# A change to a kernel

A Trainium2 kernel in Tile for eight cores. Each change is traced through the code before it is run; then its result is given, and at the end why.

## The inputs

From the reference program:

~~~python
D_MODEL = 1024
BATCH = 1
SEQ = 512
DEPTH = 1
N_META = 16
CHUNK = 64
PAD = CHUNK - N_META
M_HEADS = 4
R_HEADS = 4
HEAD_DIM = D_MODEL // (M_HEADS + R_HEADS)
M_WIDTH = M_HEADS * HEAD_DIM
R_WIDTH = R_HEADS * HEAD_DIM
MIX_WIDTH = M_WIDTH + R_WIDTH
PROJ_WIDTH = 4 * M_WIDTH + 4 * R_WIDTH + 2 * M_HEADS
PEER_HEADS = 8
PEER_KEYS = 128
PEER_EXPERTS = PEER_KEYS * PEER_KEYS
PEER_TOPK = 16
PEER_QDIM = 256
PEER_TOKEN_BLOCK = 256
ROPE_BASE = 10000.0
EPS = 1e-6
kernel_name = "hymba_mlstm_retnet_peer_block"
F32 = jnp.float32
_drawn_inputs = setup_float32
def setup_float32(seed: int = 0) -> dict:
    key = jax.random.key(0)
    ks = jax.random.split(key, 16)
    nrm = jax.random.normal
    x = nrm(ks[0], (BATCH, SEQ, D_MODEL), F32)
    meta_tokens = nrm(ks[1], (N_META, D_MODEL), F32)
    norm1_w = 1.0 + 0.01 * nrm(ks[2], (DEPTH, D_MODEL), F32)
    w_in = nrm(ks[3], (DEPTH, D_MODEL, PROJ_WIDTH), F32) * D_MODEL ** -0.5
    i_bias = 0.1 * nrm(ks[4], (DEPTH, M_HEADS), F32)
    f_bias = jnp.linspace(3.0, 6.0, M_HEADS, dtype=F32)[None, :] + 0.01 * nrm(ks[5], (DEPTH, M_HEADS), F32)
    gate_bias = jnp.concatenate([i_bias, f_bias], axis=-1)
    m_norm_w = 1.0 + 0.01 * nrm(ks[6], (DEPTH, M_WIDTH), F32)
    r_norm_w = 1.0 + 0.01 * nrm(ks[7], (DEPTH, R_WIDTH), F32)
    w_out = nrm(ks[8], (DEPTH, MIX_WIDTH, D_MODEL), F32) * MIX_WIDTH ** -0.5
    norm2_w = 1.0 + 0.01 * nrm(ks[9], (DEPTH, D_MODEL), F32)
    peer_w_query = nrm(ks[10], (DEPTH, D_MODEL, PEER_HEADS * PEER_QDIM), F32) * D_MODEL ** -0.5
    peer_sub_keys = nrm(ks[11], (DEPTH, 2, PEER_KEYS, PEER_QDIM // 2), F32) * (PEER_QDIM // 2) ** -0.5
    peer_w_down = nrm(ks[12], (DEPTH, PEER_EXPERTS, D_MODEL), F32) * D_MODEL ** -0.5
    peer_w_up = nrm(ks[13], (DEPTH, PEER_EXPERTS, D_MODEL), F32) * PEER_HEADS ** -0.5
    final_norm_w = 1.0 + 0.01 * nrm(ks[14], (D_MODEL,), F32)
    return {"x": x, "meta_tokens": meta_tokens, "norm1_w": norm1_w, "w_in": w_in,
            "gate_bias": gate_bias, "m_norm_w": m_norm_w, "r_norm_w": r_norm_w, "w_out": w_out,
            "norm2_w": norm2_w, "peer_w_query": peer_w_query, "peer_sub_keys": peer_sub_keys,
            "peer_w_down": peer_w_down, "peer_w_up": peer_w_up, "final_norm_w": final_norm_w}
def setup_float32(seed=0):
    import zlib
    import numpy as np
    out = dict(_drawn_inputs(seed))
    spreads = {}
    factors = {'m_norm_w': 23.843, 'r_norm_w': 41.726, 'norm2_w': 21.29, 'final_norm_w': 33.123}
    for name, (base, spread) in spreads.items():
        noise = np.random.default_rng([zlib.crc32(name.encode()), seed]).standard_normal(out[name].shape)
        drawn = base * np.exp(spread * noise) if base else spread * noise
        out[name] = __import__('jax').numpy.asarray(drawn.astype(out[name].dtype))
    for name, factor in factors.items():
        out[name] = (out[name] * factor).astype(out[name].dtype)
    return out
def setup_inputs():
    return {k: jnp.asarray(v).astype(jnp.bfloat16) for k, v in setup_float32(0).items()}
~~~

## The kernel

This version passes the check below. Parts that the changes do not touch are left out, as marked.

~~~python
import contextlib
import numpy as np
from concourse import mybir
import concourse.bass as bass
F32 = mybir.dt.float32
BF = mybir.dt.bfloat16
FH = mybir.dt.float16
U32 = mybir.dt.uint32
I32 = mybir.dt.int32
ALU = mybir.AluOpType
AF = mybir.ActivationFunctionType
AX = mybir.AxisListType
# ... lines 13 to 21 left out
def bc(ap, axis, n):
    shape = list(ap.shape)
    shape[axis] = n
    return ap.broadcast_to(shape)
def _cand_segments():
    segs, off = [], 0
    for k1 in range(8):
        n = 16 // (k1 + 1)
        segs.append((off, k1, n))
        off += n
    return segs, off, off + 8
def _tables():
# ... lines 34 to 38 left out
    rope = np.zeros((2, 128, 2, 528), np.float16)
    rope[0, :, 0] = 1.0
    rope[1, :, 0] = cs
    rope[1, :, 1] = sn
    core = np.zeros((8, 128, 16), np.float32)
# ... lines 44 to 52 left out
    code = np.zeros(ncand, np.int32)
    for off, k1, n in segs:
        code[off:off + n] = k1 * 16 + np.arange(n)
    code[o8:o8 + 8] = (np.arange(8) + 8) * 16
    return rope, core, np.ascontiguousarray(np.broadcast_to(code[None, :], (128, ncand)))
def kernel(tc, ins, outs):
    nc = tc.nc
    out = outs[0]
    V, S, G, T = nc.vector, nc.scalar, nc.gpsimd, nc.tensor
    segs, o8, NC = _cand_segments()
    rope_np, core_np, code_np = _tables()
    d_rope = nc.inline_tensor(rope_np, name="rope_tab")
    d_core = nc.inline_tensor(core_np, name="core_tab")
    d_code = nc.inline_tensor(code_np, name="code_tab")
    pid = nc.sync.partition_id()
    m4 = pid & 4
    mix = m4 >> 2
    hd = pid & 3
# ... lines 71 to 80 stand in the diff
    def after(inst, other):
# ... lines 82 to 87 stand in the diff
        cst["cc"] = cst["cm"].__enter__()
        cst["n"] = 0
    def closed():
        cst["cm"].__exit__(None, None, None)
    def a2a(dst, src, pat, form):
        cc = cst["cc"]
        r = cc.sems[cst["n"]]
        cst["n"] += 1
        inc = cc.remote_dma_broadcast_einops(dst, src, remote_sem=r, **{form: pat})
        cc.wait_inc(r, inc, acquire=[dst])
    wdT = P0.tile([128, 8, 2048], BF, name="wdT")
    wu = P0.tile([128, 16, 1024], BF, name="wu")
    xall = [P0.tile([128, 8, 8, 32], FH, name="xall%d" % i) for i in range(2)]
    ysend = [P0.tile([128, 8, 32], FH, name="ysend%d" % i) for i in range(2)]
    yrecv = [P0.tile([128, 8, 32], FH, name="yrecv%d" % i) for i in range(2)]
    act = P0.tile([128, 2, 16, 256], BF, name="act")
    q16 = P0.tile([128, 2, 2, 256], FH, name="q16")
    wq = P0.tile([128, 8, 256], BF, name="wq")
    keysT = P0.tile([128, 1, 256], BF, name="keysT")
    coreT = P0.tile([128, 16], F32, name="coreT")
    ident32 = P0.tile([128, 128], F32, name="ident32")
    tri32 = P0.tile([128, 128], F32, name="tri32")
    ones32 = P0.tile([128, 128], F32, name="ones32")
    nmask = P0.tile([128, 128], F32, name="nmask")
    ident16 = P0.tile([128, 128], FH, name="ident16")
    perm16 = P0.tile([128, 128], FH, name="perm16")
    identb = P0.tile([128, 128], BF, name="identb")
    iok = P0.tile([128, 16, 16], FH, name="iok")
    ion = P0.tile([128, 128], I32, name="ion")
    code = P0.tile([128, NC], I32, name="code")
    h2 = [P0.tile([128, 8, 32], F32, name="h2_%d" % i) for i in range(2)]
    wrow = P0.tile([24, 128], BF, name="wrow")
    wvf = P0.tile([128, 3, 8], F32, name="wvf")
    onesb = P0.tile([128, 128], BF, name="onesb")
    isM = coreT[:, 0:1]
    isR = coreT[:, 1:2]
    V.memset(onesb[:], 1.0)
    epst = P0.tile([128, 1], F32, name="epst")
    V.memset(epst[:], EPS)
    V.memset(ones32[:], 1.0)
    G.affine_select(ident32[:], ones32[:], [[-1, 128]], ALU.is_equal, 0.0, base=0, channel_multiplier=1)
    G.affine_select(tri32[:], ones32[:], [[1, 128]], ALU.is_ge, 0.0, base=0, channel_multiplier=-1)
    G.tensor_scalar(nmask[:], tri32[:], -1.0e4, 1.0e4, ALU.mult, ALU.add)
    G.tensor_copy(ident16[:], ident32[:])
    G.tensor_copy(identb[:], ident32[:])
    G.tensor_copy(perm16[:, 0:64], ident32[:, 64:128])
    G.tensor_copy(perm16[:, 64:128], ident32[:, 0:64])
    warm = P0.tile([128, 512], BF, name="warm")
    V.memset(warm[:], 0.0)
    wbk = wps.tile([128, 512], F32, name="wbk")
    def heat(n, w=None, m=None):
        w = warm[:, 0:128] if w is None else w
        m = warm[:] if m is None else m
        for _ in range(n):
            hm = T.matmul(wbk[:, 0:m.shape[-1]], w, m, start=True, stop=True)
        return hm
    heat(24)
    P1 = tc.alloc_tile_pool(name="mixer", bufs=1)
    wo = P1.tile([128, 8, 1024], BF, name="wo")
    xmine = P1.tile([32, 2, 1024], BF, name="xmine")
    xT = P1.tile([128, 8, 528], BF, name="xT")
    w1 = P1.tile([128, 8], BF, name="w1")
    wg = P1.tile([128, 8, 8], BF, name="wg")
    wsrc = ins["w_in"][0].rearrange("(k p) c -> p k c", p=128)
    wbase = m4 * 512 + hd * 128
    nc.sync.dma_start_transpose(out=xT[:, :, 0:16], in_=ins["meta_tokens"][:, :])
    nc.sync.dma_start_transpose(out=xT[:, :, 16:528], in_=ins["x"][0])
    gb = P1.tile([128, 8], BF, name="gb")
    nc.scalar.dma_start(out=w1[:], in_=ins["norm1_w"][0].rearrange("(k p) -> p k", p=128))
    nc.scalar.dma_start(out=gb[:], in_=bc(ins["gate_bias"][0:1, :], 0, 128))
    nc.scalar.dma_start(out=wg[:], in_=wsrc[:, :, 4096:4104])
    wosrc = ins["w_out"][0].rearrange("(h p) d -> p h d", p=128)
    nc.scalar.dma_start(out=wo[:, :, 0:256], in_=wosrc[:, :, 0:256])
    S.preload_act_table_set("natural_log_exp_and_others")
    win = P1.tile([128, 8, 514], BF, name="win")
    rope = P1.tile([128, 2, 528], FH, name="rope")
    def load_win(q):
        nc.sync.dma_start(out=win[:, :, 128 * q:128 * q + 128], in_=wsrc[:, :, bass.ds(wbase + 512 * q, 128)])
    nc.sync.dma_start(out=coreT[:], in_=d_core[bass.ds(pid, 1), :, :].rearrange("o p f -> p (o f)"))
    load_win(0)
    load_win(1)
    nc.sync.dma_start(out=rope[:], in_=d_rope[bass.ds(mix, 1), :, :, :].rearrange("o p a f -> p (o a) f"))
    load_win(2)
    load_win(3)
    nw2 = P1.tile([128, 2, 128], BF, name="nw2")
# ... lines 173 to 190 stand in the diff
    for k in range(8):
        if k in (2, 6):
            G.tensor_tensor(sq[:, k, :], xT[:, k, :], xT[:, k, :], ALU.mult)
        else:
            S.activation(sq[:, k, :], xT[:, k, :], AF.Square)
        xo = V.tensor_scalar(xw[:, k, :], xT[:, k, :], wvf[:, 0, k:k + 1], None, ALU.mult)
    g4 = P1.tile([128, 8, 2, 4], F32, name="g4")
    g4o = V.tensor_tensor(g4[:], wg[:].rearrange("p k (a h) -> p k a h", a=2),
                    bc(bc(coreT[:, 8:12].unsqueeze(1).unsqueeze(1), 1, 8), 2, 2), ALU.mult)
    with nc.allow_low_precision(reason="selection of one bf16 weight"):
        V.tensor_reduce(win[:, :, 512:514], g4[:], AX.X, ALU.add)
    after(g4o, xo)
    gbs = P1.tile([128, 2, 4], F32, name="gbs")
    V.tensor_tensor(gbs[:], gb[:].rearrange("p (a h) -> p a h", a=2),
                    bc(coreT[:, 8:12].unsqueeze(1), 1, 2), ALU.mult)
    gbias = P1.tile([128, 2], F32, name="gbias")
    V.tensor_reduce(gbias[:], gbs[:], AX.X, ALU.add)
    for k in (0, 2):
        hmm = heat(3, m=xw[:, k, 0:512])
    G.iota(iok[:], [[1, 16], [0, 16]], base=0, channel_multiplier=0, allow_small_or_imprecise_dtypes=True)
    G.iota(ion[:], [[1, 128]], base=0, channel_multiplier=0)
    def tk(c):
        return (0, 16) if c == 0 else (16 + 128 * (c - 1), 128)
    ssb = bank([128, 18])
    ssum = P1.tile([128, 5], F32, name="ssum")
    V.memset(ssum[:], 1024.0)
    for c in range(5):
        o, n = tk(c)
        for k in range(8):
            smm = T.matmul(ssb[:n, c:c + 1], sq[:, k, o:o + n], onesb[:, 0:1], start=k == 0, stop=k == 7)
            if k == 0:
                after(smm, hmm)
# ... lines 223 to 225 left out
        return P1.tile([128, w], F32, name=name)
    lrs, rstd = sm("lrs"), sm("rstd")
    S.activation(lrs[:], ssum[:], AF.Ln, scale=1.0 / 1024, bias=epst[:])
    S.activation(rstd[:], lrs[:], AF.Exp, scale=-0.5)
    qT = P1.tile([128, 512], FH, name="qT")
    kT = P1.tile([128, 528], FH, name="kT")
    qr = P1.tile([128, 512], FH, name="qr")
    kr = P1.tile([128, 528], FH, name="kr")
    qb = bank([128, 512])
    for k in range(8):
        qmm = T.matmul(qb[:], win[:, k, 0:128], xw[:, k, 16:528], start=k == 0, stop=k == 7)
        if k == 0:
            after(qmm, smm)
    graw = P1.tile([128, 5, 2], F32, name="graw")
    V.memset(graw[:], 0.0)
    for c in range(5):
        o, n = tk(c)
        for k in range(8):
            gmm = T.matmul(ssb[:n, 8 + 2 * c:10 + 2 * c], xw[:, k, o:o + n], win[:, k, 512:514], start=k == 0, stop=k == 7)
            if k == 0:
                after(gmm, qmm)
    V.tensor_copy(graw[:, 1:5, :], ssb[:, 10:18].rearrange("p (c a) -> p c a", a=2))
    V.tensor_copy(graw[:16, 0, :], ssb[:16, 8:10])
    kmb = bank([128, 16])
    for k in range(8):
        kmm = T.matmul(kmb[:], win[:, k, 128:256], xw[:, k, 0:16], start=k == 0, stop=k == 7)
        if k == 0:
            after(kmm, gmm)
    kb = bank([128, 512])
    for k in range(8):
        T.matmul(kb[:], win[:, k, 128:256], xw[:, k, 16:528], start=k == 0, stop=k == 7)
    zeros = P1.tile([128, 128], F32, name="zeros")
    G.memset(zeros[:], 0.0)
    gi, ff, e1, lf, lfm = sm("gi"), sm("ff"), sm("e1"), sm("lf"), sm("lfm")
    pre, FF, u = sm("pre"), sm("FF"), sm("u")
    V.tensor_tensor(ff[:], graw[:, :, 1], rstd[:], ALU.mult)
    V.tensor_scalar(ff[:], ff[:], gbias[:, 1:2], None, ALU.add)
    V.tensor_single_scalar(e1[:], ff[:], -80.0, ALU.max)
    S.activation(e1[:], e1[:], AF.Exp, scale=-1.0)
    e1ln = S.activation(e1[:], e1[:], AF.Ln, bias=1.0)
    V.tensor_tensor(gi[:], graw[:, :, 0], rstd[:], ALU.mult)
    V.tensor_scalar(gi[:], gi[:], gbias[:, 0:1], isM, ALU.add, ALU.mult)
    V.scalar_tensor_tensor(lf[:], e1[:], -1.0, ff[:], ALU.mult, ALU.min)
    V.scalar_tensor_tensor(lf[:], lf[:], isM, coreT[:, 2:7], ALU.mult, ALU.add)
    V.memset(lfm[:], 0.0)
    V.tensor_copy(lfm[:16, 0:1], lf[:16, 0:1])
    V.tensor_copy(lfm[:, 1:5], lf[:, 1:5])
    V.tensor_tensor_scan(pre[:], lfm[:], zeros[:, 0:5], 0.0, ALU.add, ALU.add)
    V.tensor_tensor(pre[:], pre[:], lfm[:], ALU.subtract)
    fb = bank([128, 8])
    T.matmul(fb[:, 0:5], tri32[:], lfm[:], start=True, stop=False)
    fmm = T.matmul(fb[:, 0:5], ones32[:], pre[:], start=False, stop=True)
    uu = V.tensor_tensor(u[:], gi[:], fb[:, 0:5], ALU.subtract)
    dg = P1.tile([128, 5, 128], F32, name="dg")
    Mb = P1.tile([128, 512], F32, name="Mb")
# ... lines 281 to 288 stand in the diff
            if c == 0:
                T.matmul(ubm[:], ones32[:16, :], dg[:16, 0, 0:16], start=True, stop=True)
                V.tensor_reduce(m0[:], ubm[:], AX.X, ALU.max)
                V.tensor_single_scalar(m0[:], m0[:], 0.0, ALU.max)
# ... lines 293 to 318 stand in the diff
                          reason="gate chain first")
    kmc = V.tensor_copy(kr[:, 0:16], kmb[:])
    after(kmc, uu)
    rotate(qT, qr, 0, 256, 16)
    rotate(kT, kr, 0, 16, 0)
    rotate(kT, kr, 16, 272, 0)
    vt = P1.tile([128, 5, 129], FH, name="vt")
    on = P1.tile([128, 4, 128], F32, name="on")
    th = P1.tile([128, 4, 128], F32, name="th")
# ... lines 328 to 342 stand in the diff
    post = P1.tile([128, 4, 128], F32, name="post")
    V.tensor_scalar(nwr[:], nw2[:, 1, :], isR, None, ALU.mult)
    V.tensor_scalar(nwb[:], nw2[:, 0, :], isM, None, ALU.mult)
    onw = P1.tile([128, 4, 128], F32, name="onw")
    mcol, emr = sm("mcol", 4), sm("emr", 4)
# ... lines 348 to 373 stand in the diff
    hh = P1.tile([128, 4, 128], F32, name="hh")
    den, dneg = sm("den", 4), sm("dneg", 4)
    bst = P1.tile([128, 4, 6], F32, name="bst")
    mv = P1.tile([128, 4, 2], F32, name="mv")
# ... lines 378 to 515 stand in the diff
            for k in range(8):
                mm(b[:], wq[:, k, 128 * p:128 * p + 128], xall[hf][:, :, k, :], start=k == 0, stop=k == 7)
            S.copy(q16[:, hf, p, :].rearrange("p (g r t) -> p r g t", g=2, r=8), b[:].rearrange("p r (g t) -> p r g t", g=2))
        fence()
    def down(hf, *es_):
        for e in es_:
            b = bank([128, 2, 256], tag="dn")
            for i in range(2):
                for k in range(8):
                    mm(b[:, i, :].rearrange("p (r f) -> p r f", r=8), wdT[:, k, 128 * (e + i):128 * (e + i) + 128],
                             xall[hf][:, :, k, :], start=k == 0, stop=k == 7)
# ... lines 527 to 541 stand in the diff
                mm(b[:, i, p, :], q16[:, hf, p, 128 * i:128 * i + 128], keysT[:, 0, 128 * p:128 * p + 128], start=True, stop=True)
        op = V.scalar_tensor_tensor(scp[:].rearrange("p t a n -> p (t a) n"),
                               b[:].rearrange("p t a n -> p (t a) n").bitcast(I32), -128,
# ... lines 545 to 550 stand in the diff
        scr = [rp.tile([128, 128], F32, name="scr%d" % i) for i in range(4)]
        for t in range(2):
            for p in range(2):
                vm_ = V.max(s16[:, t, p, 0:8], scf[:, t, p, :])
                if gate is not None and t + p == 2:
                    after(vm_, gate)
        for t in range(2):
            for p in range(2):
                V.match_replace(scr[2 * t + p][:], s16[:, t, p, 0:8], scf[:, t, p, :], -3.0e38)
        for t in range(2):
            for p in range(2):
                V.max(s16[:, t, p, 8:16], scr[2 * t + p][:])
        ii = rp.tile([128, 2, 2, 16], I32, name="ii")
        ih = rp.tile([128, 2, 2, 16], FH, name="ih")
        cand = rp.tile([128, 2, NC], F32, name="cand")
        for off, k1, n in segs:
            V.tensor_tensor(cand[:, :, off:off + n], bc(s16[:, :, 0, k1:k1 + 1], 2, n), s16[:, :, 1, 0:n], ALU.add)
        V.tensor_tensor(cand[:, :, o8:o8 + 8], s16[:, :, 0, 8:16], bc(s16[:, :, 1, 0:1], 2, 8), ALU.add)
        V.tensor_single_scalar(ii[:], s16[:].bitcast(I32), 127, ALU.bitwise_and)
        V.tensor_copy(ih[:], ii[:])
        ci = cand[:].bitcast(I32)
        V.scalar_tensor_tensor(ci, ci, -256, bc(code[:].unsqueeze(1), 1, 2), ALU.bitwise_and, ALU.bitwise_or)
        top = rp.tile([128, 2, 16], F32, name="top")
        scr2 = [rp.tile([128, NC], F32, name="scrb%d" % i) for i in range(2)]
# ... lines 575 to 580 left out
        kk = rp.tile([128, 2, 2, 16], I32, name="kk")
        kf = rp.tile([128, 2, 2, 16], FH, name="kf")
        ti = top[:].bitcast(I32)
# ... lines 584 to 586 left out
        ex = rp.tile([128, 2, 16], F32, name="ex")
        zz = rp.tile([128, 2], F32, name="zz")
        V.tensor_tensor(ex[:], top[:], bc(top[:, :, 0:1], 2, 16), ALU.subtract)
        xe = S.activation(ex[:], ex[:], AF.Exp)
        for o in behind:
            after(xe, o)
        trip = rp.tile([128, 3, 2, 16], FH, name="trip")
        eq = rp.tile([128, 2, 2, 16, 16], FH, name="eq")
        for a in range(2):
            V.tensor_tensor(eq[:, a], bc(kf[:, a].unsqueeze(2), 2, 16), bc(iok[:].unsqueeze(1), 1, 2), ALU.is_equal)
        for a in range(2):
            V.tensor_tensor(eq[:, a], eq[:, a], bc(ih[:, :, a, :].unsqueeze(3), 3, 16), ALU.mult)
        with nc.allow_low_precision(reason="sum of one nonzero small integer"):
            for a in range(2):
                V.tensor_reduce(trip[:, a], eq[:, a].rearrange("p t k s -> p t s k"), AX.X, ALU.add)
        V.tensor_reduce(zz[:], ex[:], AX.X, ALU.add)
        V.reciprocal(zz[:], zz[:])
        V.tensor_tensor(trip[:, 2], ex[:], bc(zz[:].unsqueeze(2), 2, 16), ALU.mult)
        return trip
    def rout_send(trip, hold=False):
        rsend = rp.tile([16, 8, 3, 32], FH, name="rsend")
        rrecv = rrecvs[0 if hold else 1]
        for a in range(3):
            b = bank([16, 2, 8, 16], FH)
            for t in range(2):
                tp(b[:, t].rearrange("p r f -> p (r f)"), trip[:, a, t, :], ident16[:])
            rs_ = S.copy(rsend[:, :, a, :].rearrange("p r (t f) -> p r t f", t=2), b[:].rearrange("p t r f -> p r t f"))
        fence()
        if hold:
            G.tensor_copy(rrecv[:, 0, 0:2], wdT[:, 0, 1024:2048:512])
            opened(4, rrecvs[0][:], rrecvs[1][:], grecv[:])
        a2a(rrecv[:], rsend[:], "R p S a f -> S (R p) a f", "rearrange")
        return rrecv, rs_
    def onehot(rrecv, g, gate=None):
        A = ohp.tile([128, 128, 16], FH, name="A")
        B = ohp.tile([128, 128, 16], FH, name="B")
        ts = slice(16 * g, 16 * g + 16)
        op = V.tensor_tensor(A[:], iot[:], bc(rrecv[:, 0, ts].unsqueeze(1), 1, 128), ALU.is_equal)
        V.tensor_tensor(B[:], iot[:], bc(rrecv[:, 1, ts].unsqueeze(1), 1, 128), ALU.is_equal)
        V.tensor_tensor(B[:], B[:], bc(rrecv[:, 2, ts].unsqueeze(1), 1, 128), ALU.mult)
        if gate is not None:
            after(op, gate)
        return A, B
    def gate_tile(hf, g, AB):
        gs2 = gsend[:, hf].rearrange("p s i t -> p (s i) t")
        A, B = AB
        for q in range(4):
            b = bank([128, 4, 128])
            for i in range(4):
                mm(b[:, i, :], B[:, :, 4 * q + i], A[:, :, 4 * q + i], start=True, stop=True)
            last = S.copy(gs2[:, :, 16 * g + 4 * q:16 * g + 4 * q + 4], b[:].rearrange("p t i -> p i t"))
        fence()
        return last
    def gate_send(hf):
        a2a(grecv[:, hf], gsend[:, hf], "R p S i f -> S p R i f", "rearrange")
    wusrc = ins["peer_w_up"][0].rearrange("(e p) d -> p e d", p=128)
    def load_wu(lo, hi, src):
        g = V.tensor_copy(wu[:, lo:hi, 0:1].rearrange("p a b -> p (a b)"), src)
        for i in range(lo, hi, 2):
            nc.sync.dma_start(out=wu[:, i:i + 2, :], in_=wusrc[:, i:i + 2, :])
        return g
# ... lines 648 to 663 stand in the diff
    g4_ = down(1, 2, 4)
# ... lines 665 to 671 stand in the diff
    gate_tile(0, 0, oh)
    oh = onehot(r0, 1)
# ... lines 674 to 680 stand in the diff
    oh = onehot(r1, 1)
    glu = down(1, 12, 14)
    glast = gate_tile(1, 1, oh)
    gate_send(1)
    closed()
    acc = P2.tile([128, 2, 8, 32], F32, name="acc")
    s2f = P2.tile([128, 2, 8, 32], BF, name="s2f")
    hwf = P2.tile([128, 2, 8, 32], F32, name="hwf")
    for hf in range(2):
        for e in range(16):
            a4 = act[:, hf, e].rearrange("p (r f) -> p r f", r=8)
            V.tensor_tensor(a4, a4, grecv[:, hf, :, e, :], ALU.mult)
    def up(hf, ds, tag="bk"):
        b = bank([128, len(ds), 256], tag=tag)
        fence()
        for i, d in enumerate(ds):
            for e in range(16):
                mm(b[:, i, :], wu[:, e, 128 * d:128 * d + 128], act[:, hf, e, :], start=e == 0, stop=e == 15)
        return b
    rcvs = {}
    for hf, d0, n in ((0, 0, 8), (1, 0, 4), (1, 4, 3), (1, 7, 1)):
        rcvs[hf, d0] = P2.tile([128, 8, n, 32], BF, name="rcv%d%d" % (hf, d0))
    def send(hf, d0, n, banks, behind=None):
        snd = P2.tile([128, 8, n, 32], BF, name="snd%d%d" % (hf, d0))
        rcv = rcvs[hf, d0]
        o = 0
        for b in banks:
            m = b.shape[1]
            cp = S.copy(snd[:, :, o:o + m, :], b[:].rearrange("p d (s f) -> p s d f", s=8))
            if behind is not None:
                after(cp, behind.pop(0))
                behind = behind or None
            o += m
        a2a(rcv[:], snd[:], "R p S d f -> S p R d f", "rearrange")
        return rcv
    def absorb(hf, d0, n, rcv):
        hs = slice(d0, d0 + n)
        V.tensor_reduce(acc[:, hf, hs], rcv[:].rearrange("p r d f -> p d f r"), AX.X, ALU.add)
        V.tensor_tensor(h2[hf][:, hs], h2[hf][:, hs], acc[:, hf, hs], ALU.add)
        sq_ = S.activation(s2f[:, hf, hs], h2[hf][:, hs], AF.Square)
        V.tensor_tensor(hwf[:, hf, hs], h2[hf][:, hs], bc(wvf[:, 2, hs].unsqueeze(2), 2, 32), ALU.mult)
        return sq_
    orecvs = [b[0:32].rearrange("p h s i t -> p (h s i t)").rearrange("p (r d) -> p r d", r=8) for b in (gsend, grecv)]
    def final(hf):
        osend = P2.tile([32, 1024], BF, name="osend%d" % hf)
# ... lines 726 to 768 left out
~~~

## The check

Each version is built for the chip and then run in the instruction-level simulator with its race detector on. The run must end, and the outputs must be finite and agree with the reference within bounds. A version can fail by a data race, a semaphore race, a deadlock, NaN or inf, wrong values, a read of memory that it has not written, or a refusal by the build. The simulator fills memory that was never written with NaN and refuses most reads of bytes that still belong to an earlier tile. Tile gives a tile its slot at its first write; tiles of one tag take their slots in the order in which the code first writes them, while other ready work may be reordered; a deadlock over slots is found when the kernel is built.

## Change 1, to the kernel above

~~~diff
--- before.py
+++ after.py
@@ -71,10 +71,15 @@
     es = contextlib.ExitStack()
     P0 = es.enter_context(tc.sbuf_pool(name="keep", bufs=1))
     wps = es.enter_context(tc.psum_pool(name="wps", bufs=1))
-    pst = contextlib.ExitStack()
-    ps = pst.enter_context(tc.psum_pool(name="ps", bufs=7))
-    pools = {"bk": ps}
-    def bank(shape, dt=F32, tag="bk"):
+    pools = {"bk": es.enter_context(tc.psum_pool(name="ps2", bufs=4)),
+             "dn": es.enter_context(tc.psum_pool(name="ps3", bufs=3))}
+    rot = {"n": 0}
+    def bank(shape, dt=F32, tag=None):
+        if tag is None:
+            tag = "bk"
+            if rot["n"] is not None:
+                tag = "bk" if rot["n"] % 7 < 4 else "dn"
+                rot["n"] += 1
         return pools[tag].tile(shape, dt, name=tag, tag=tag)
     def bcast(dst, src, rows=128):
         nc.sync.dma_start(out=dst, in_=src)
@@ -82,6 +87,22 @@
         tc.add_manual_dep(inst.ins, other.ins.name,
                           mybir.DependencyInfo(mybir.DependencyClass.NoSync, mybir.DependencyReason.DATA),
                           reason="issue order")
+    def seq(*insts):
+        for a, b in zip(insts, insts[1:]):
+            after(b, a)
+    st = {"cur": None, "prev": None}
+    def note(inst):
+        if st["prev"] is not None:
+            after(inst, st["prev"])
+            st["prev"] = None
+        st["cur"] = inst
+        return inst
+    def mm(*a, **k):
+        return note(T.matmul(*a, **k))
+    def tp(*a, **k):
+        return note(T.transpose(*a, **k))
+    def fence():
+        st["prev"] = st["cur"]
     cst = {}
     def opened(n, *bufs):
         cst["cm"] = tc.collective(replica_groups=RG, shared_outs=list(bufs), sems=n)
@@ -173,18 +194,17 @@
     nc.sync.dma_start(out=nw2[:, 0, :], in_=bc(ins["m_norm_w"][0:1, bass.ds(hd * 128, 128)], 0, 128))
     nc.sync.dma_start(out=nw2[:, 1, :], in_=bc(ins["r_norm_w"][0:1, bass.ds(hd * 128, 128)], 0, 128))
     for i in range(2):
+        nc.sync.dma_start(out=xmine[:, i, :], in_=ins["x"][0, bass.ds(pid * 32 + 256 * i, 32), :])
+    nc.sync.dma_start(out=wrow[8:16, :], in_=ins["norm2_w"][0].rearrange("(k p) -> k p", p=128))
+    nc.sync.dma_start(out=wrow[16:24, :], in_=ins["final_norm_w"].rearrange("(k p) -> k p", p=128))
+    nc.sync.dma_start(out=wrow[0:8, :], in_=ins["norm1_w"][0].rearrange("(k p) -> k p", p=128))
+    for i in range(2):
         nc.sync.dma_start_transpose(out=wdT[:, :, 512 * i:512 * i + 512],
                                     in_=ins["peer_w_down"][0, 512 * i:512 * i + 512, :])
     nc.sync.dma_start_transpose(out=keysT[:], in_=ins["peer_sub_keys"][0].rearrange("a n q -> (a n) q"))
     for i in range(1, 4):
         nc.sync.dma_start(out=wo[:, :, 256 * i:256 * i + 256], in_=wosrc[:, :, 256 * i:256 * i + 256])
-    for i in range(2):
-        nc.sync.dma_start(out=xmine[:, i, :], in_=ins["x"][0, bass.ds(pid * 32 + 256 * i, 32), :])
-    nc.sync.dma_start(out=wrow[8:16, :], in_=ins["norm2_w"][0].rearrange("(k p) -> k p", p=128))
-    nc.sync.dma_start(out=wrow[16:24, :], in_=ins["final_norm_w"].rearrange("(k p) -> k p", p=128))
-    nc.sync.dma_start(out=wrow[0:8, :], in_=ins["norm1_w"][0].rearrange("(k p) -> k p", p=128))
     nc.sync.dma_start(out=code[:], in_=d_code[:, :])
-    nc.sync.dma_start(out=wq[:], in_=ins["peer_w_query"][0].rearrange("(k p) c -> p k c", p=128))
     V.tensor_copy(wvf[:, 0, :], w1[:])
     xw = P1.tile([128, 8, 528], FH, name="xw")
     sq = P1.tile([128, 8, 528], BF, name="sq")
@@ -281,8 +301,9 @@
     m0 = sm("m0", 1)
     ubm = bank([128, 16])
     ub, lnr = sm("ub"), sm("lnr")
-    def running(c0, c1, behind=None):
+    def running(c0, c1):
         ubc = bank([128, 256])
+        sc_ = []
         for c in range(c0, c1):
             n = tk(c)[1]
             V.tensor_scalar(dg[:n, c, :n], ident32[:n, :n], u[:n, c:c + 1], None, ALU.mult)
@@ -293,26 +314,27 @@
             else:
                 lo = 128 * (c - 1)
                 bl = lo % 256
-                um = T.matmul(ubc[:, bl:bl + 128], ones32[:], dg[:, c, :], start=True, stop=True)
-                if behind is not None:
-                    after(um, behind)
-                V.tensor_tensor_scan(Mb[:, lo:lo + 128], ubc[:, bl:bl + 128], zeros[:],
-                                     m0[:, 0:1] if c == 1 else Mb[:, lo - 1:lo], ALU.max, ALU.max)
+                mm(ubc[:, bl:bl + 128], ones32[:], dg[:, c, :], start=True, stop=True)
+        for c in range(c0, c1):
+            if c > 0:
+                lo = 128 * (c - 1)
+                bl = lo % 256
+                sc_.append(V.tensor_tensor_scan(Mb[:, lo:lo + 128], ubc[:, bl:bl + 128], zeros[:],
+                                                m0[:, 0:1] if c == 1 else Mb[:, lo - 1:lo], ALU.max, ALU.max))
+        return sc_
     running(0, 3)
     V.tensor_copy(FF[:], fb[:, 0:5])
     V.tensor_scalar(lnr[:], lrs[:], -0.5, float(-0.5 * np.log(128.0)), ALU.mult, ALU.add)
     V.tensor_tensor(ub[:], u[:], lnr[:], ALU.add)
-    def rotate(dst, raw, lo, hi, off, behind=None):
+    def rotate(dst, raw, lo, hi, off):
         n = hi - lo
         b = bank([128, n])
-        rm = T.matmul(b[:], perm16[:], raw[:, lo:hi], start=True, stop=True)
-        if behind is not None:
-            after(rm, behind)
+        mm(b[:], perm16[:], raw[:, lo:hi], start=True, stop=True)
         t1 = P1.tile([128, n], FH, name="rt1_%d_%d" % (off, n))
         t2 = P1.tile([128, n], FH, name="rt2_%d_%d" % (off, n))
-        V.tensor_tensor(t2[:], b[:], rope[:, 1, off + lo:off + hi], ALU.mult)
+        v1 = V.tensor_tensor(t2[:], b[:], rope[:, 1, off + lo:off + hi], ALU.mult)
         (G if n > 16 else V).tensor_tensor(t1[:], raw[:, lo:hi], rope[:, 0, off + lo:off + hi], ALU.mult)
-        V.tensor_tensor(dst[:, lo:hi], t1[:], t2[:], ALU.add)
+        return v1, V.tensor_tensor(dst[:, lo:hi], t1[:], t2[:], ALU.add)
     for cp in (S.copy(qr[:], qb[:]), S.copy(kr[:, 16:528], kb[:])):
         tc.add_manual_dep(cp.ins, e1ln.ins.name,
                           mybir.DependencyInfo(mybir.DependencyClass.NoSync, mybir.DependencyReason.DATA),
@@ -328,15 +350,16 @@
     for c in range(5):
         G.tensor_copy(vt[:tk(c)[1], c, 128:129], isM[:tk(c)[1]])
     def values(c0, c1):
+        ons = []
         for c in range(c0, c1):
             o, n = tk(c)
             b = bank([128, 256])
             for k in range(8):
-                vm = T.matmul(b[:n, :], xw[:, k, o:o + n], win[:, k, 256:512], start=k == 0, stop=k == 7)
+                mm(b[:n, :], xw[:, k, o:o + n], win[:, k, 256:512], start=k == 0, stop=k == 7)
             S.activation(vt[:n, c, 0:128], b[:n, 0:128], AF.Copy, scale=rstd[:n, c:c + 1])
             if c > 0:
-                V.tensor_scalar(on[:, c - 1, :], b[:, 128:256], rstd[:, c:c + 1], -80.0, ALU.mult, ALU.max)
-        return vm
+                ons.append(V.tensor_scalar(on[:, c - 1, :], b[:, 128:256], rstd[:, c:c + 1], -80.0, ALU.mult, ALU.max))
+        return ons
     nwb = P1.tile([128, 128], F32, name="nwb")
     nwr = P1.tile([128, 128], F32, name="nwr")
     sg = P1.tile([128, 4, 128], F32, name="sg")
@@ -348,26 +371,29 @@
     V.scalar_tensor_tensor(mcol[:], lrs[:, 1:5], -0.5, FF[:, 1:5], ALU.mult, ALU.add)
     def sides(half):
         hs = slice(2 * half, 2 * half + 2)
-        S.activation(th[:, hs], on[:, hs], AF.Exp, scale=-1.0)
+        first = S.activation(th[:, hs], on[:, hs], AF.Exp, scale=-1.0)
         S.activation(th[:, hs], th[:, hs], AF.Ln, bias=1.0)
         S.activation(th[:, hs], th[:, hs], AF.Exp, scale=-1.0)
+        return first
     def mcols(half):
         hs = slice(2 * half, 2 * half + 2)
         mcb = bank([128, 2])
         for c in range(2):
             lo = 256 * half + 128 * c
-            T.matmul(mcb[:, c:c + 1], Mb[0:1, lo:lo + 128], ones32[0:1, 0:1], start=True, stop=True)
-        V.tensor_tensor(mcol[:, hs], mcol[:, hs], mcb[:], ALU.add)
+            mm(mcb[:, c:c + 1], Mb[0:1, lo:lo + 128], ones32[0:1, 0:1], start=True, stop=True)
+        mo = V.tensor_tensor(mcol[:, hs], mcol[:, hs], mcb[:], ALU.add)
         S.activation(emr[:, hs], mcol[:, hs], AF.Exp, scale=-1.0)
+        return mo
     def sides2(half):
         hs = slice(2 * half, 2 * half + 2)
         if half:
-            S.activation(sg[:, hs], th[:, hs], AF.Identity, scale=isM, bias=isR)
+            so = S.activation(sg[:, hs], th[:, hs], AF.Identity, scale=isM, bias=isR)
         else:
-            V.tensor_scalar(sg[:, hs], th[:, hs], isM, isR, ALU.mult, ALU.add)
+            so = V.tensor_scalar(sg[:, hs], th[:, hs], isM, isR, ALU.mult, ALU.add)
         G.tensor_tensor(onw[:, hs], on[:, hs], bc(nwr[:].unsqueeze(1), 1, 2), ALU.mult)
         G.tensor_tensor(post[:, hs], th[:, hs], onw[:, hs], ALU.mult)
         G.tensor_tensor(post[:, hs], post[:, hs], bc(nwb[:].unsqueeze(1), 1, 2), ALU.add)
+        return so
     Dm = P1.tile([128, 5, 512], FH, name="Dm")
     dd = P1.tile([128, 4, 128], F32, name="dd")
     Pm = P1.tile([128, 5, 512], FH, name="Pm")
@@ -378,138 +404,159 @@
     rh = sm("rh", 4)
     yy = P1.tile([128, 4, 128], FH, name="yy")
     def attend(half):
+        dds, pms = [], []
         for c in range(2 * half + 3):
             o, n = tk(c)
             lo, hi = max(128 * max(c - 1, 0), 256 * half), 256 * half + 256
             dl = 128 * (c - 1)
             if c > 0 and dl >= 256 * half:
-                V.scalar_tensor_tensor(dd[:, c - 1, :], Mb[:, dl:dl + 128], u[:, c:c + 1], nmask[:], ALU.subtract, ALU.max)
+                dds.append(V.scalar_tensor_tensor(dd[:, c - 1, :], Mb[:, dl:dl + 128], u[:, c:c + 1], nmask[:], ALU.subtract, ALU.max))
                 S.activation(Dm[:, c, dl:dl + 128], dd[:, c - 1, :], AF.Exp, scale=-1.0, bias=lnr[:, c:c + 1])
                 if dl + 128 < hi:
                     S.activation(Dm[:, c, dl + 128:hi], Mb[:, dl + 128:hi], AF.Exp, scale=-1.0, bias=ub[:, c:c + 1])
             else:
                 S.activation(Dm[:n, c, lo:hi], Mb[:n, lo:hi], AF.Exp, scale=-1.0, bias=ub[:n, c:c + 1])
-            b = bank([128, 256])
-            smm_ = T.matmul(b[:n, 0:hi - lo], kT[:, o:o + n], qT[:, lo:hi], start=True, stop=True)
-            V.tensor_tensor(Pm[:n, c, lo:hi], b[:n, 0:hi - lo], Dm[:n, c, lo:hi], ALU.mult)
-        return smm_
-    def outs(half):
-        b = bank([128, 2, 129])
+            if c % 2 == 0:
+                b2 = bank([128, 2, 256])
+                for e in range(c, min(c + 2, 2 * half + 3)):
+                    o2, n2 = tk(e)
+                    lo2 = max(128 * max(e - 1, 0), 256 * half)
+                    mm(b2[:n2, e % 2, 0:hi - lo2], kT[:, o2:o2 + n2], qT[:, lo2:hi], start=True, stop=True)
+            b = b2[:, c % 2, :]
+            pms.append(V.tensor_tensor(Pm[:n, c, lo:hi], b[:n, 0:hi - lo], Dm[:n, c, lo:hi], ALU.mult))
+        return dds, pms
+    def outs(half, i, b):
+        c = 2 * half + i
+        for jj in range(c + 2):
+            n = tk(jj)[1]
+            mm(b[:, i, :], Pm[:n, jj, 128 * c:128 * c + 128], vt[:n, jj, :], start=jj == 0, stop=jj == c + 1)
+    def finish_a(half, b):
+        hs = slice(2 * half, 2 * half + 2)
+        o = [V.scalar_tensor_tensor(dneg[:, hs], b[:, :, 128], -1.0, emr[:, hs], ALU.mult, ALU.max)]
+        o.append(V.tensor_tensor(den[:, hs], b[:, :, 128], dneg[:, hs], ALU.max))
+        o.append(V.reciprocal(den[:, hs], den[:, hs]))
+        return o
+    def finish_b(half, b):
+        hs = slice(2 * half, 2 * half + 2)
+        o = []
         for i in range(2):
             c = 2 * half + i
-            for jj in range(c + 2):
-                n = tk(jj)[1]
-                om = T.matmul(b[:, i, :], Pm[:n, jj, 128 * c:128 * c + 128], vt[:n, jj, :], start=jj == 0, stop=jj == c + 1)
-        return b, om
-    def finish(half, b):
-        hs = slice(2 * half, 2 * half + 2)
-        V.scalar_tensor_tensor(dneg[:, hs], b[:, :, 128], -1.0, emr[:, hs], ALU.mult, ALU.max)
-        V.tensor_tensor(den[:, hs], b[:, :, 128], dneg[:, hs], ALU.max)
-        V.reciprocal(den[:, hs], den[:, hs])
+            o.append(V.scalar_tensor_tensor(hh[:, c, :], b[:, i, 0:128], den[:, c:c + 1], sg[:, c, :], ALU.mult, ALU.mult))
         for i in range(2):
             c = 2 * half + i
-            V.scalar_tensor_tensor(hh[:, c, :], b[:, i, 0:128], den[:, c:c + 1], sg[:, c, :], ALU.mult, ALU.mult)
-            V.bn_stats(bst[:, c, :], hh[:, c, :])
-            V.bn_aggr(mv[:, c, :], bst[:, c, :])
-        S.activation(rh[:, hs], mv[:, hs, 1], AF.Ln, bias=epst[:])
+            o.append(V.bn_stats(bst[:, c, :], hh[:, c, :]))
+        for i in range(2):
+            c = 2 * half + i
+            o.append(V.bn_aggr(mv[:, c, :], bst[:, c, :]))
+        ln_ = S.activation(rh[:, hs], mv[:, hs, 1], AF.Ln, bias=epst[:])
         S.activation(rh[:, hs], rh[:, hs], AF.Exp, scale=-0.5)
         for i in range(2):
             c = 2 * half + i
-            V.scalar_tensor_tensor(hh[:, c, :], hh[:, c, :], mv[:, c, 0:1], post[:, c, :], ALU.subtract, ALU.mult)
-            S.activation(yy[:, c, :], hh[:, c, :], AF.Copy, scale=rh[:, c:c + 1])
+            o.append(V.scalar_tensor_tensor(hh[:, c, :], hh[:, c, :], mv[:, c, 0:1], post[:, c, :], ALU.subtract, ALU.mult))
+            yo = S.activation(yy[:, c, :], hh[:, c, :], AF.Copy, scale=rh[:, c:c + 1])
+        return o, ln_, yo
     def deliver(half, behind):
-        hs = slice(2 * half, 2 * half + 2)
         yb = bank([128, 256], FH)
         for i in range(2):
             c = 2 * half + i
-            ty = T.transpose(yb[:, 128 * i:128 * i + 128], yy[:, c, :], ident16[:])
-            if i == 0:
-                after(ty, behind)
-        V.tensor_copy(ysend[half][:].rearrange("p s f -> p (s f)"), yb[:])
+            tp(yb[:, 128 * i:128 * i + 128], yy[:, c, :], ident16[:])
+        fence()
+        yc = V.tensor_copy(ysend[half][:].rearrange("p s f -> p (s f)"), yb[:])
+        after(yc, behind)
         if half == 0:
             G.tensor_copy(yrecv[0][:, 0, 0:2], wdT[:, 0, 0:1024:512])
             G.tensor_copy(yrecv[0][:, 1, 0:2], keysT[:, 0, 0:2])
             opened(4, yrecv[0][:], yrecv[1][:], xall[0][:], xall[1][:])
         a2a(yrecv[half][:], ysend[half][:], "R p S f -> S p R f", "rearrange")
-    values(0, 3)
-    mcols(0)
-    attend(0)
-    sides(0)
-    sides2(0)
-    vmm = values(3, 5)
-    b0, _ = outs(0)
-    finish(0, b0)
-    rotate(qT, qr, 256, 512, 16, vmm)
-    rotate(kT, kr, 272, 528, 0, vmm)
-    running(3, 5, vmm)
-    mcols(1)
-    s1_ = attend(1)
-    sides(1)
-    sides2(1)
+        return yc
     xres = P1.tile([128, 2, 8, 32], F32, name="xres")
     for hf in range(2):
         b = bank([128, 8, 32], BF)
         for d in range(8):
-            T.transpose(b[:, d, :], xmine[:, hf, 128 * d:128 * d + 128], identb[0:32, 0:32])
+            tp(b[:, d, :], xmine[:, hf, 128 * d:128 * d + 128], identb[0:32, 0:32])
         S.copy(xres[:, hf], b[:])
     wvb2 = bank([128, 24], BF)
-    T.transpose(wvb2[:], wrow[:, :], identb[0:24, 0:24])
+    tp(wvb2[:], wrow[:, :], identb[0:24, 0:24])
     V.tensor_copy(wvf[:, 1:3, :], wvb2[:, 8:24].rearrange("p (a k) -> p a k", a=2))
-    deliver(0, s1_)
-    b1, o1_ = outs(1)
-    finish(1, b1)
-    def project(hf, behind=None):
-        hb = [bank([128, 4, 32]) for _ in range(2)]
-        s2 = P0.tile([128, 8, 32], BF, name="s2_%d" % hf)
-        hw = P0.tile([128, 8, 32], F32, name="hw_%d" % hf)
-        r2 = P0.tile([128, 32], F32, name="r2_%d" % hf)
-        xn = P0.tile([128, 8, 32], FH, name="xn_%d" % hf)
-        sb = bank([128, 32])
+    on0 = values(0, 3)
+    mo0 = mcols(0)
+    after(mo0, on0[-1])
+    _, pm0 = attend(0)
+    sides(0)
+    sg0 = sides2(0)
+    fence()
+    rq = rotate(qT, qr, 256, 512, 16)
+    rk = rotate(kT, kr, 272, 528, 0)
+    sc1 = running(3, 5)
+    fence()
+    on1 = values(3, 4)
+    fence()
+    b0 = bank([128, 2, 129])
+    for i in range(2):
+        outs(0, i, b0)
+    fence()
+    fa = finish_a(0, b0)
+    fb_, _, yo0 = finish_b(0, b0)
+    seq(pm0[-1], *rq, *rk, sg0, *fa, *fb_)
+    on1 += values(4, 5)
+    fence()
+    seq(fb_[-1], *on1, *sc1)
+    yc0 = deliver(0, sc1[-1])
+    wqg = V.tensor_copy(wq[:, 0, 0:2], ysend[0][:, 0, 0:2])
+    nc.sync.dma_start(out=wq[:], in_=ins["peer_w_query"][0].rearrange("(k p) c -> p k c", p=128))
+    dd1, pm1 = attend(1)
+    fence()
+    mo1 = mcols(1)
+    fence()
+    seq(yc0, wqg, *dd1, mo1, *pm1)
+    after(sides(1), yo0)
+    sides2(1)
+    s2, hw, r2, xn, hbs = {}, {}, {}, {}, {}
+    def project(hf):
+        hb = hbs[hf] = [bank([128, 4, 32]), bank([128, 5, 32])]
+        s2[hf] = P0.tile([128, 8, 32], BF, name="s2_%d" % hf)
+        hw[hf] = P0.tile([128, 8, 32], F32, name="hw_%d" % hf)
+        o = []
         for j in range(2):
             js = slice(4 * j, 4 * j + 4)
             for d in range(4):
                 dd = 4 * j + d
                 for h in range(8):
-                    pm = T.matmul(hb[j][:, d, :], wo[:, h, 128 * dd:128 * dd + 128], yrecv[hf][:, h, :], start=h == 0, stop=h == 7)
-                    if behind is not None:
-                        after(pm, behind)
-                        behind = None
-            V.tensor_tensor(h2[hf][:, js], hb[j][:], xres[:, hf, js, :], ALU.add)
-            S.activation(s2[:, js], h2[hf][:, js], AF.Square)
-            V.tensor_tensor(hw[:, js], h2[hf][:, js], bc(wvf[:, 1, js].unsqueeze(2), 2, 32), ALU.mult)
+                    mm(hb[j][:, d, :], wo[:, h, 128 * dd:128 * dd + 128], yrecv[hf][:, h, :], start=h == 0, stop=h == 7)
+            o.append(V.tensor_tensor(h2[hf][:, js], hb[j][:, 0:4], xres[:, hf, js, :], ALU.add))
+            S.activation(s2[hf][:, js], h2[hf][:, js], AF.Square)
+            o.append(V.tensor_tensor(hw[hf][:, js], h2[hf][:, js], bc(wvf[:, 1, js].unsqueeze(2), 2, 32), ALU.mult))
+        fence()
+        return o
+    def project_norm(hf):
+        r2[hf] = P0.tile([128, 32], F32, name="r2_%d" % hf)
+        sb = hbs[hf][1][:, 4, :]
         for k in range(8):
-            T.matmul(sb[:], onesb[:], s2[:, k, :], start=k == 0, stop=k == 7)
-        heat(5, m=s2[:].rearrange("p k f -> p (k f)"))
-        S.activation(r2[:], sb[:], AF.Ln, scale=1.0 / 1024, bias=epst[:])
-        S.activation(r2[:], r2[:], AF.Exp, scale=-0.5)
-        V.tensor_tensor(xn[:], hw[:], bc(r2[:].unsqueeze(1), 1, 8), ALU.mult)
-        return pm, xn
-    def spread(hf, xn):
-        a2a(xall[hf][:], xn[:], "R p k f -> S p R k f", "repeat")
-    pm, xn0 = project(0, o1_)
-    deliver(1, pm)
-    spread(0, xn0)
-    _, xn1 = project(1)
-    spread(1, xn1)
-    closed()
-    P1.release()
-    pst.close()
-    pools["bk"] = es.enter_context(tc.psum_pool(name="ps2", bufs=4))
-    pools["dn"] = es.enter_context(tc.psum_pool(name="ps3", bufs=3))
-    P2 = tc.alloc_tile_pool(name="peer", bufs=1, reuse_waits="tile")
-    st = {"cur": None, "prev": None}
-    def note(inst):
-        if st["prev"] is not None:
-            after(inst, st["prev"])
-            st["prev"] = None
-        st["cur"] = inst
-        return inst
-    def mm(*a, **k):
-        return note(T.matmul(*a, **k))
-    def tp(*a, **k):
-        return note(T.transpose(*a, **k))
-    def fence():
-        st["prev"] = st["cur"]
+            mm(sb, onesb[:], s2[hf][:, k, :], start=k == 0, stop=k == 7)
+        fence()
+        S.activation(r2[hf][:], sb, AF.Ln, scale=1.0 / 1024, bias=epst[:])
+        return S.activation(r2[hf][:], r2[hf][:], AF.Exp, scale=-0.5)
+    def spread(hf):
+        xn[hf] = P0.tile([128, 8, 32], FH, name="xn_%d" % hf)
+        xo_ = V.tensor_tensor(xn[hf][:], hw[hf][:], bc(r2[hf][:].unsqueeze(1), 1, 8), ALU.mult)
+        a2a(xall[hf][:], xn[hf][:], "R p k f -> S p R k f", "repeat")
+        return xo_
+    pj0 = project(0)
+    seq(pm1[-1], *pj0)
+    b1 = bank([128, 2, 129])
+    outs(1, 0, b1)
+    fence()
+    ex0 = project_norm(0)
+    outs(1, 1, b1)
+    fence()
+    fa = finish_a(1, b1)
+    xn0 = spread(0)
+    fb_, ln1, _ = finish_b(1, b1)
+    seq(pj0[-1], *fa, xn0, *fb_)
+    after(ln1, ex0)
+    note(heat(6))
+    fence()
+    deliver(1, fb_[-1])
     def query(hf):
         for p in range(2):
             b = bank([128, 8, 32])
@@ -527,15 +574,8 @@
             fence()
             glu = S.activation(act[:, hf, e:e + 2, :], b[:], AF.Gelu)
         return glu
-    iot = P2.tile([128, 128, 16], FH, name="iot")
-    G.iota(iot[:], [[1, 128], [0, 16]], base=0, channel_multiplier=0, allow_small_or_imprecise_dtypes=True)
-    gsend = P2.tile([128, 2, 8, 16, 32], BF, name="gsend")
-    grecv = P2.tile([128, 2, 8, 16, 32], BF, name="grecv")
-    rp = tc.alloc_tile_pool(name="route", bufs=2, reuse_waits="tile")
-    ohp = tc.alloc_tile_pool(name="onehot", bufs=2, reuse_waits="tile")
-    rrecvs = [P2.tile([128, 3, 32], FH, name="rrecv%d" % i) for i in range(2)]
     def scores(hf):
-        scp = rp.tile([128, 2, 2, 128], I32, name="scp")
+        scp = act[:, 1, 8 + 4 * hf:12 + 4 * hf, :].rearrange("p e f -> p (e f)").bitcast(I32).rearrange("p (t a n) -> p t a n", t=2, a=2)
         b = bank([128, 2, 2, 128])
         for i in range(2):
             for p in range(2):
@@ -545,6 +585,24 @@
                                bc(ion[:].unsqueeze(1), 1, 4), ALU.bitwise_and, ALU.bitwise_or)
         fence()
         return scp, op
+    rot["n"] = None
+    query(0)
+    down(0, 0)
+    scp0, op0 = scores(0)
+    down(0, 2)
+    project(1)
+    project_norm(1)
+    spread(1)
+    closed()
+    P1.release()
+    P2 = tc.alloc_tile_pool(name="peer", bufs=1, reuse_waits="tile")
+    iot = P2.tile([128, 128, 16], FH, name="iot")
+    G.iota(iot[:], [[1, 128], [0, 16]], base=0, channel_multiplier=0, allow_small_or_imprecise_dtypes=True)
+    gsend = P2.tile([128, 2, 8, 16, 32], BF, name="gsend")
+    grecv = P2.tile([128, 2, 8, 16, 32], BF, name="grecv")
+    rp = tc.alloc_tile_pool(name="route", bufs=2, reuse_waits="tile")
+    ohp = tc.alloc_tile_pool(name="onehot", bufs=2, reuse_waits="tile")
+    rrecvs = [P2.tile([128, 3, 32], FH, name="rrecv%d" % i) for i in range(2)]
     def route(hf, scp, behind=(), gate=None):
         scf = scp[:].bitcast(F32)
         s16 = rp.tile([128, 2, 2, 16], F32, name="s16")
@@ -648,16 +706,10 @@
     for i in range(2, 4):
         nc.sync.dma_start_transpose(out=wdT[:, :, 512 * i:512 * i + 512],
                                     in_=ins["peer_w_down"][0, 512 * i:512 * i + 512, :])
-    query(0)
-    down(0, 0)
-    scp0, op0 = scores(0)
-    gate = load_wu(0, 4, xall[1][:, 0, 0, 0:4])
-    after(gate, op0)
-    down(0, 2)
+    down(0, 4)
     query(1)
-    down(0, 4)
     scp1, _ = scores(1)
-    t0 = route(0, scp0, gate=gate)
+    t0 = route(0, scp0)
     down(0, 6)
     down(1, 0)
     r0, rs0 = rout_send(t0, True)
@@ -665,7 +717,7 @@
     t1 = route(1, scp1, (rs0, g4_))
     down(1, 6)
     down(0, 8, 10)
-    gate = load_wu(4, 10, r0[:, 0, 0:6])
+    gate = load_wu(0, 6, r0[:, 0, 0:6])
     r1, _ = rout_send(t1)
     oh = onehot(r0, 0, gate)
     down(0, 12)
@@ -674,7 +726,7 @@
     down(0, 14)
     gate_tile(0, 1, oh)
     gate_send(0)
-    gate = load_wu(10, 16, r1[:, 0, 0:6])
+    gate = load_wu(6, 16, r1[:, 0, 0:10])
     oh = onehot(r1, 0, gate)
     down(1, 8, 10)
     gate_tile(1, 0, oh)
~~~

### Trace

**Step 1, the hunks.**
- Pools: `ps` (7) becomes `ps2` (4, tag "bk") and `ps3` (3, "dn"), with a 7-count rotation until `rot["n"] = None`.
- Helpers: `note`, `mm`, `tp`, `fence` move up; `seq` is new.
- Loads: `xmine` and `wrow` load earlier; `wq` moves behind a guard.
- `running`: matmuls first, then scans.
- `rotate`, `values`, `sides`, `mcols`, `sides2`: return instructions.
- `attend`: two score blocks per bank.
- `outs`, `finish` and `project` are split; the norm sum moves to `hb[1][:, 4]`.
- Order: `spread(0)` precedes `deliver(1)`; query(0), down(0,0), scores(0) and down(0,2) come before `project(1)`.
- `scp` moves into `act[:, 1, 8:16]`.
- `load_wu` ranges become 0–6 and 6–16.

**Step 2, PSUM space.** `wbk` takes one bank, "bk" four, "dn" three: eight, which the Trainium skill gives as the number of 2 KiB banks per partition. The largest tile, `[128, 2, 256]` F32, is 2048 bytes. `[128, 5, 32]` is 640.

**Step 3, slots.** Calls in code order: 0–3 `ssb`, `qb`, `kmb`, `kb` (bk); 4–6 `fb`, `ubm`, `ubc` (dn); 7–9 three rotates (bk); 10 xres (bk), 11 xres and 12 `wvb2` (dn); 13 values (dn), 14–15 values, 16 mcols, 17 attend c=0 (bk); 18 attend c=2, 19–20 rotates (dn); 21 `ubc`, 22 values(3), 23 `b0`, 24 values(4) (bk); 25 `yb`, 26–27 attend(1) (dn); 28 attend c=4, 29 mcols, 30–31 `hb` (bk); 32 `b1`, 33 `yb` (dn).
The tight place is 21–24. `seq(fb_[-1], *on1, *sc1)` holds 21 until both `on1` are done, and 22 until `finish_b`. `b0` is the third slot and 24 the fourth; its earlier holder, 17, is freed by `pm0`, which precedes all of these. Four tiles, four slots: no cycle.
Next, 28–31 take the slots of 21–24, whose VectorE readers all precede `yc0`, which follows `sc1[-1]`; the ScalarE copies into `vt` wait only for their own matmuls and `rstd`. Tiles 25–27 replace 18–20, freed by `pm0`, `rq`, `rk`. In the fixed phase, query(0) takes the slots of 28 and 29, freed by `pm1` and `mo1`; scores(0) takes one freed by `project`. It closes.

**Step 4, edges pointing against code order.** In `seq(yc0, wqg, *dd1, mo1, *pm1)` the `pm1` instructions are written before `mo1`; `sc1` is written before `fb_`; `sg0` before `rq`. Does any earlier one feed the later one it now follows?
- `mo1` needs `Mb[0:1, 256:512]` and bank 29. The fence puts its matmuls after the score matmuls, not after `pm1`.
- `fb_` needs `b0`, `emr[:, 0:2]`, `sg[:, 0:2]` and `post[:, 0:2]`. `sc1` writes `Mb[:, 256:512]`, which none of these reads.
- `on1[0]` writes `on[:, 2]`; half 0 reads only `on[:, 0:2]`.
- `sg0` reads `th`, `isM`, `isR`, nothing from `rotate`, and `rq` reads nothing from `sg0`.
No cycle in data or slots. Whether the builder takes an edge to an instruction written later is not printed; `add_manual_dep` records it by name and it is drawn at compile time.

**Step 5, TensorE fences.** `fence` links only the first later `mm`/`tp` to the last earlier one. `deliver(0)`'s transposes follow values(4), and attend(1) follows those transposes. They need `yy`, thus `finish_b(0)`, whose inputs all come earlier. The first `sides(1)` activation follows `yo0`, and `ln1` follows `ex0`, both on ScalarE with the predecessor earlier in code.

**Step 6, `attend` indices.** Half 0: c=0 writes blocks e=0 (16 rows, 256 columns) and e=1 (lo2=0, 256 columns); c=2 writes e=2 (lo2=128, 128 columns). Half 1: c=0 fills e=0,1; c=2 fills 2 and 3 (lo2=256 both); c=4 fills only 4, lo2=384. The read `b[:n, 0:hi - lo]` with `b2[:, c % 2, :]` has the same extents. Each matmul is a complete group with start=True; the second clears bits, not the first block's data, as the Trainium skill's PSUM page says of `first_mm`. Both writes precede the vector reads in code, and Tile orders one bank between engines.

**Step 7, other shared banks.** `outs(1, 0, b1)` ends its group before `outs(1, 1, b1)` starts. In `project_norm` the sum into `hb[1][:, 4]` comes in code after VectorE's read of `hb[1][:, 0:4]`, and Tile orders one bank between engines. No bank conflict remains.

**Step 8, `running`.** For (0,3): c=0 makes `m0`; c=1,2 write columns 0 and 128; scan c=1 starts from `m0`, c=2 from `Mb[:, 127]`. For (3,5): lo=256 and 384, starting from `Mb[:, 255]` and `Mb[:, 383]`. All seeds are written.

**Step 9, `scp` in `act`.** `act[:, 1, 8:12, :]` is 1024 bf16, or 512 I32, equal to 2·2·128; hf=1 takes 12:16. Could `down` overwrite it early? down(1, 8, 10) and down(1, 12, 14) come in code after route(0) and route(1), the readers, in the same tile, so Tile orders write after read. Earlier writes reach only e=0..7.

**Step 10, moved reads.** `wq`: `wqg` writes two columns from `ysend[0]`, the load overwrites them, and `query(0)` follows in code. `wrow` and `xmine` are loaded before their transposes. down(0,2) reads `wdT` to column 512 and down(0,4) to 768, within the first 1024. attend(1) reads `kT` from 272 on after `rk`. `sides2(1)` precedes `finish_b(1)`. `xres` precedes `project(0)`.

**Step 11, exchanges.** The four semaphores now serve deliver 0, spread 0, deliver 1, spread 1, one each. `query(0)` reads `xall[0]` inside the window after its `wait_inc(..., acquire=[dst])`, as `project` reads `yrecv`. Every core uses the same order and each wait concerns an earlier send, so no core waits on another in a ring. The two guards on `wdT` and `keysT` still hold the opening behind the first transposes; the later transposes are written after `closed()`.

**Step 12, `load_wu`.** (0,6) takes six values of `r0`, (6,16) ten of `r1`; both ranges step by two and cover all 16 rows. `route(0, scp0)` leaves gate None, which its test allows. `P1.release()` follows the last `wo` and `xres` reads.

**Step 13, weighing.** No fault found. The riskiest new accesses are the early `xall[0]` read, closed by `cc.wait_inc(r, inc, acquire=[dst])`, and the bank hold across 21–24, closed by four "bk" slots. The residual risk is a deadlock from the reversed edges. The forecast is a pass.

Verdict before the run: it passes the check (chance of passing: 77 in 100).

### Result

The version passed the check.

## Why change 1 passed

A near version deadlocked:

~~~text
concourse.bass_interp.DeadlockException: Deadlock detected!
Core 0, ins I-570, InstTensorScalarPtr from kernel.py::318 deadlocked waiting for instruction I-616, InstTensorScalarPtr from kernel.py::357 to start in instruction I-570
Core 0, ins I-572, InstMatmult from kernel.py::101 deadlocked waiting for instruction I-570, InstTensorScalarPtr from kernel.py::318 to complete in instruction I-572
Core 0, ins I-573, InstTensorScalarPtr from kernel.py::318 deadlocked waiting for instruction I-572, InstMatmult from kernel.py::101 to complete in instruction I-573
[cut]
~~~

From that version to this one (the hunks that bear on the fault; 3 others are left out):

~~~diff
--- before.py
+++ after.py
@@ -316,4 +316,8 @@
                 bl = lo % 256
                 mm(ubc[:, bl:bl + 128], ones32[:], dg[:, c, :], start=True, stop=True)
+        for c in range(c0, c1):
+            if c > 0:
+                lo = 128 * (c - 1)
+                bl = lo % 256
                 sc_.append(V.tensor_tensor_scan(Mb[:, lo:lo + 128], ubc[:, bl:bl + 128], zeros[:],
                                                 m0[:, 0:1] if c == 1 else Mb[:, lo - 1:lo], ALU.max, ALU.max))
@@ -415,6 +419,9 @@
             if c % 2 == 0:
                 b2 = bank([128, 2, 256])
+                for e in range(c, min(c + 2, 2 * half + 3)):
+                    o2, n2 = tk(e)
+                    lo2 = max(128 * max(e - 1, 0), 256 * half)
+                    mm(b2[:n2, e % 2, 0:hi - lo2], kT[:, o2:o2 + n2], qT[:, lo2:hi], start=True, stop=True)
             b = b2[:, c % 2, :]
-            mm(b[:n, 0:hi - lo], kT[:, o:o + n], qT[:, lo:hi], start=True, stop=True)
             pms.append(V.tensor_tensor(Pm[:n, c, lo:hi], b[:n, 0:hi - lo], Dm[:n, c, lo:hi], ALU.mult))
         return dds, pms
~~~

The change could most easily have broken in `running(3, 5)`. `seq(fb_[-1], *on1, *sc1)` holds the first scan until `on1[1]`, whose `values(4, 5)` matmuls stand, by fences, behind every matmul of `running(3, 5)`. In the passing version both matmuls into `ubc` are written before any scan, so neither waits for one, and the chain ends.

In the near version, the c=4 matmul was written after the c=3 scan, in the same bank. Tile serialises two engines' accesses to one bank of a tile in code order, so that matmul waited for the scan to complete. The message matches: I-570, the scan, waits for I-616 to start (likely `on1[1]`); I-572, the matmul, waits for I-570; I-573, the next scan, waits for I-572. The return from I-616 through fences to I-572 is likely, since the message is cut.

`attend(1)` risked a like ring: the second score matmul waited for `pm1[0]`, that for `mo1`, and `mcols(1)` is fenced behind the last score matmul. That one writes another bank, and no printed edge puts it behind the second, so the code alone does not close this ring. Writing both blocks first removes the risk; no run isolates it.

The rule is the code's edges plus Tile's same-bank ordering, confirmed by the message.

On a chip. No chip run of this version is shown, and a pass in the simulator leaves that open.

The trace in hindsight. Step 4's "after the score matmuls" is loose: as step 5 says, a fence ties `mcols(1)` only to the last of them. The outcome was right, but the trace reached only part of the reason. Step 3 closes the slots of 21 to 24, and step 4 tests the reversed edges for data and slots. Neither asks whether a later matmul must wait for an earlier read of the same bank; step 8 checks only the columns and the scan seeds. Step 6 notes for `attend` that "Both writes precede the vector reads in code" without using it against the `mo1` edge. The pass settles step 4's open doubt: an edge to an instruction written later is accepted. Step 3's slot count rests on no bank being taken in the left-out lines; the printed calls recount the same.

To carry over. When issue-order edges make an early reader wait for later work, check whether a matmul that this work is fenced behind is written after that read in the same PSUM bank. Writing all the bank's matmuls before its first read avoids that ring.
